# A change to a kernel

A Trainium2 kernel in Tile. Each change is traced through the code before it is run; then its result is given, and at the end why.

## The inputs

From the reference program:

~~~python
D_MODEL = 1024
BATCH = 1
SEQ = 512
DEPTH = 2
GRID_W = 64
CTX_LEN = 256
N_MIXERS = 2
N_POOL_GROUPS = 4
POOL_WINDOWS = (2, 4, 8, 16)
POOL_GROUP_DIM = D_MODEL // N_POOL_GROUPS
HEAD_DIM = 128
N_Q_HEADS = D_MODEL // HEAD_DIM
N_KV_HEADS = 2
Q_PER_KV = N_Q_HEADS // N_KV_HEADS
QKV_DIM = (N_Q_HEADS + 2 * N_KV_HEADS) * HEAD_DIM
ROPE_THETA = 10000.0
Q_BLOCK = 128
D_FF = 4 * D_MODEL
N_MOD = 6
EPS = 1e-6
N_POOL_LAYERS = (DEPTH + 1) // 2
N_ATTN_LAYERS = DEPTH // 2
kernel_name = 'hybrid_pool_attn_dit_block'
_drawn_inputs = setup_inputs
def setup_inputs(seed: int = 0) -> dict:
    key = jax.random.key(seed)
    ks = jax.random.split(key, 20)
    f32 = jnp.float32
    nrm = lambda k, shape: jax.random.normal(k, shape, f32)
    gain = lambda k, shape: 1.0 + 0.05 * nrm(k, shape)
    return {
        'x': nrm(ks[0], (BATCH, SEQ, D_MODEL)),
        'c': nrm(ks[1], (BATCH, D_MODEL)),
        'ctx': nrm(ks[2], (BATCH, CTX_LEN, D_MODEL)),
        'c_ctx': nrm(ks[3], (D_MODEL,)),
        'w_ada': nrm(ks[4], (DEPTH, D_MODEL, N_MOD * D_MODEL)) * (0.5 * D_MODEL ** -0.5),
        'b_ada': 0.01 * nrm(ks[5], (DEPTH, N_MOD * D_MODEL)),
        'g_mix_pre': gain(ks[6], (DEPTH, D_MODEL)),
        'g_mix_post': gain(ks[7], (DEPTH, D_MODEL)),
        'g_mlp_pre': gain(ks[8], (DEPTH, D_MODEL)),
        'g_mlp_post': gain(ks[9], (DEPTH, D_MODEL)),
        'w_pool': nrm(ks[10], (N_POOL_LAYERS, N_POOL_GROUPS, POOL_GROUP_DIM, POOL_GROUP_DIM)) * POOL_GROUP_DIM ** -0.5,
        'pool_scale': 1.0 + 0.1 * nrm(ks[11], (N_POOL_LAYERS, D_MODEL)),
        'w_qkv': nrm(ks[12], (N_ATTN_LAYERS, D_MODEL, QKV_DIM)) * D_MODEL ** -0.5,
        'g_q': gain(ks[13], (N_ATTN_LAYERS, HEAD_DIM)),
        'g_k': gain(ks[14], (N_ATTN_LAYERS, HEAD_DIM)),
        'w_o': nrm(ks[15], (N_ATTN_LAYERS, D_MODEL, D_MODEL)) * D_MODEL ** -0.5,
        'w_mlp_in': nrm(ks[16], (DEPTH, D_MODEL, D_FF)) * D_MODEL ** -0.5,
        'w_mlp_out': nrm(ks[17], (DEPTH, D_FF, D_MODEL)) * D_FF ** -0.5,
    }
def setup_inputs(seed=0):
    import zlib
    import numpy as np
    out = dict(_drawn_inputs(seed))
    spreads = {}
    factors = {'g_mix_pre': 3.306, 'g_mix_post': 2.891, 'g_mlp_post': 2.846, 'g_q': 8.0, 'g_k': 8.0}
    for name, (base, spread) in spreads.items():
        noise = np.random.default_rng([zlib.crc32(name.encode()), seed]).standard_normal(out[name].shape)
        drawn = base * np.exp(spread * noise) if base else spread * noise
        out[name] = __import__('jax').numpy.asarray(drawn.astype(out[name].dtype))
    for name, factor in factors.items():
        out[name] = (out[name] * factor).astype(out[name].dtype)
    return out
~~~

## The kernel

This version passes the check below. Parts that the changes do not touch are left out, as marked.

~~~python
from contextlib import ExitStack
import numpy as np
import concourse.bass as bass
from concourse import mybir
from concourse._compat import with_exitstack
from concourse.masks import make_identity
F32 = mybir.dt.float32
F32R = mybir.dt.float32r
BF16 = mybir.dt.bfloat16
AF = mybir.ActivationFunctionType
ALU = mybir.AluOpType
AX = mybir.AxisListType
PSUM = bass.MemoryType.PSUM
P = 128
D = 1024
KT = D // P
LAT = 512
CTX = 256
TOK = LAT + CTX
NL = LAT // P
NT = TOK // P
# ... lines 22 to 27 left out
HALO = 8
BW = P + 2 * HALO
SEGS = ((0, LAT), (LAT, CTX))
SH1, SC1, GT1, SH2, SC2, GT2 = range(6)
TC_OPTS = dict(schedule_with_timeline_sim=True)
class Steps:
    def __init__(self):
        self.items = []
    def at(self, t, fn, *args):
        self.items.append((t, len(self.items), fn, args))
    def run(self):
        for _, _, fn, args in sorted(self.items, key=lambda z: z[:2]):
            fn(*args)
@with_exitstack
def backbone(ctx: ExitStack, tc, x, c, ctx_in, c_ctx, w_ada, b_ada, g_mix_pre, g_mix_post,
             g_mlp_pre, g_mlp_post, w_pool, pool_scale, w_qkv, g_q, g_k, w_o, w_mlp_in,
             w_mlp_out, rope, band, out):
    nc = tc.nc
    sy, ve, sc, gp, te = nc.sync, nc.vector, nc.scalar, nc.gpsimd, nc.tensor
    const = ctx.enter_context(tc.tile_pool(name="const", bufs=1))
# ... lines 48 to 52 left out
    def residents(stack):
        pool = stack.enter_context(tc.tile_pool(name="residents", bufs=1, side="right"))
        return (pool.tile([P, NT, D], F32, name="xr"), pool.tile([P, 2, D], F32, name="gate"),
                pool.tile([P, D], BF16, name="junk"))
    xr, gate, junk = residents(held[0])
    psA = ctx.enter_context(tc.tile_pool(name="psA", bufs=2, space=PSUM))
    psB = ctx.enter_context(tc.tile_pool(name="psB", bufs=4, space=PSUM))
    spill = ctx.enter_context(tc.tile_pool(name="spill", bufs=1, space=bass.MemoryType.DRAM)).tile([P, NT, D], F32, name="spill")
    acc = const.tile([P, NT * D], F32, name="acc")
# ... lines 62 to 64 left out
    cond = const.tile([P, KT, 32], F32, name="cond")
    sel = const.tile([P, 32], F32, name="sel")
    mods = [const.tile([P, 48, 2], F32, name=f"mods{i}") for i in range(2)]
    avec = [[const.tile([P, KT, 2], F32, name=f"avec{i}{s}") for s in range(2)] for i in range(2)]
    nhalf = const.tile([P, 4], F32, name="nhalf")
    grow = const.tile([P, 2, HD], F32, name="grow")
    ra = const.tile([P, 2 * KT * TOK], F32R, name="ra")
# ... lines 72 to 77 left out
    def open_units():
# ... lines 79 to 81 left out
        unit.extend(units[:, 4096 * i: 4096 * (i + 1)] for i in range(2))
    hH = ra[:, 0:KT * TOK].rearrange("p (k n) -> p k n", n=TOK)
    hL = ra[:, KT * TOK:].rearrange("p (k n) -> p k n", n=TOK)
    accv = acc.rearrange("p (t n) -> p t n", n=D)
    def raw_load(src, width, pool=None):
        t = (pool or pools[0]).tile([P, 2048], F32, tag="raw", name="raw")
        d = sy.dma_start(t.rearrange("p (a b) -> p a b", b=width), src)
        if pinned[0]:
            tc.keep_in_program_order(d)
        return t
    def work_tile():
        return tmp.tile([P, D], F32, tag="t", name="work")
    def sm_tile(tag):
        return small.tile([P, 8], F32, tag=tag, name=tag, bufs=2 if tag == "gc" else 8)
    def split_halves(raw, hi, lo):
        for q in range(2):
            z = slice(1024 * q, 1024 * q + 1024)
            sc.copy(hi[:, z], raw[:, z])
            ve.tensor_tensor(out=lo[:, z], in0=raw[:, z], in1=hi[:, z], op=ALU.subtract)
    def split(raw, hi, lo, pin=False, pool_hi=False, pool_lo=False, q=None):
        if q is not None:
            raw, hi, lo = (z[:, 512 * q:512 * q + 512] for z in (raw, hi, lo))
        a = gp.tensor_copy(hi, raw) if pool_hi else sc.copy(hi, raw)
        if pin:
            tc.keep_in_program_order(a)
        b = (gp if pool_lo else ve).tensor_tensor(out=lo, in0=raw, in1=hi, op=ALU.subtract)
        if pin:
            tc.keep_in_program_order(b)
    HALVES, THIRDS = ((0, 512), (512, 512)), ((0, 512), (512, 256), (768, 256))
    class Ring:
        def __init__(self, slots, halves=False):
            self.slots, self.n, self.halves = slots, 0, halves
        def load(self, src, width, pin=False, wait=None):
            raw = raw_load(src, width, rawp)
# ... lines 116 to 120 left out
            elif wait is None:
                split(raw, hi, lo, pin)
            else:
                wait.append((raw, hi, lo))
            f = lambda a: a.rearrange("p (k n) -> p k n", n=width)
            return f(hi), f(lo)
    def mean_square(src, ss, n):
        sc.activation(junk[:, 0:src.shape[-1]], src, AF.Square, scale=float(D) ** -0.5, accum_out=ss[:, n:n + 1])
        sc.activation(ss[:, n + 4:n + 5], ss[:, n:n + 1], AF.Identity, bias=ss[:, n + 3:n + 4] if n else eps)
    def rstd(ss, parts):
        r = sm_tile("rs")
        gp.tensor_tensor(out=r[:, 0:1], in0=ss[:, parts + 3:parts + 4], in1=nhalf[:, 0:1], op=ALU.pow)
        return r
    def row_rstd(src):
        ss = sm_tile("ss")
        mean_square(src, ss, 0)
        return rstd(ss, 1)
    make_identity(nc, ident)
    onesr = const.tile([P, 2], F32R, name="onesr")
    ve.memset(nhalf, -0.5)
# ... lines 141 to 146 stand in the diff
    row = lambda a: a.rearrange("l (r p) -> (l r) p", p=P)
    xt = x.rearrange("b (t p) d -> p (b t) d", p=P)
    ct = ctx_in.rearrange("b (t p) d -> p (b t) d", p=P)
    xload = lambda t: sy.dma_start(xr[:, t, :], xt[:, t, :] if t < NL else ct[:, t - NL, :])
# ... lines 151 to 166 stand in the diff
    pp = psB.tile([P, 512], F32, tag="b", name="pp")
    te.transpose(pp[:, 128:256], pr2, ident)
    te.transpose(pp[:, 0:128], pr1, ident)
    ve.tensor_reduce(out=sel, in_=ident.rearrange("p (j c) -> p c j", c=32), axis=AX.X, op=ALU.add)
    sc.activation(cond[:, :, 0:2].rearrange("p k c -> p c k"),
# ... lines 172 to 177 stand in the diff
        nk = 2048 // width
# ... lines 179 to 202 stand in the diff
                         in1=cols[:, i * 48 + at: i * 48 + at + w].unsqueeze(2).broadcast_to([P, w, nc_]),
                         op=ALU.add)
        if m in (SC1, SC2):
            s = 0 if m == SC1 else 1
            g0 = 96 + s * 16 + i * KT + 2 * j
            ve.scalar_tensor_tensor(out=avec[i][s][:, 2 * j:2 * j + w, 0:nc_], in0=mods[i][:, at:at + w, 0:nc_],
                                    scalar=1.0,
                                    in1=cols[:, g0:g0 + w].unsqueeze(2).broadcast_to([P, w, nc_]),
                                    op0=ALU.add, op1=ALU.mult)
    def ada_sum(i, m, j, nc_, part):
        raw = raw_load(w_ada[i, :, m * D + j * 256: m * D + (j + 1) * 256]
                       .rearrange("(k p) n -> p k n", p=P), 256).rearrange("p (k n) -> p k n", n=256)
        rows = []
        for c in range(nc_):
            r = small.tile([P, 256], F32, tag="rows", name="rows", bufs=3)
            z = ve.tensor_scalar(out=r, in0=raw[:, 0, :], scalar1=cond[:, 0, c:c + 1], scalar2=None, op0=ALU.mult)
            rows.append(r)
            tc.keep_in_program_order(z)
        for k in range(1, KT):
            for c, r in enumerate(rows):
                ve.scalar_tensor_tensor(out=r, in0=raw[:, k, :], scalar=cond[:, k, c:c + 1], in1=r,
                                        op0=ALU.mult, op1=ALU.add)
        for c, r in enumerate(rows):
            ve.transpose(raw[:, c, :], r)
        ve.tensor_reduce(out=part.rearrange("p (c g) -> p c g", c=nc_),
                         in_=raw[:, 0:nc_, :].rearrange("p c (g q) -> p c g q", q=32), axis=AX.X, op=ALU.add)
    def ada_fin(i, m, parts, nc_):
        n = 4 * nc_
        ps = psB.tile([P, 512], F32, tag="b", name="psada")
        stale[0] = 4
        for a in range(4):
            te.matmul(ps[32 * a:32 * a + 32, 0:2 * n], sel,
                      parts.rearrange("p (u c b a) -> p a u b c", c=nc_, b=2, a=4)[:, a], start=True, stop=True)
        ada_out(i, m, 0, ps[:, 0:2 * n], nc_, 8)
    def gate_cols(i, m, ci):
        gc = sm_tile("gc")
        g0 = (0 if m == GT1 else 16) + i * KT
        z = ve.tensor_tensor(out=gc, in0=mods[i][:, m * KT:(m + 1) * KT, ci], in1=gpc[:, g0:g0 + KT],
                         op=ALU.mult)
        if (i, m) == (1, GT2):
            tc.keep_in_program_order(z)
        return gc
    def gate_rows(i, m, ci):
        gc = gate_cols(i, m, ci)
        for h in range(2):
            ps = psB.tile([P, 512], F32, tag="b", name="psg")
            for k in range(4):
                te.matmul(ps[:, k * P:(k + 1) * P], gc[:, 4 * h + k:4 * h + k + 1].broadcast_to([P, P]), ident,
                          start=True, stop=True)
            sc.copy(gate[:, ci, 512 * h:512 * h + 512], ps)
    def gate_diag(i, m, ci, to=None):
        to = ci if to is None else to
        gc = gate_cols(i, m, ci)
        gh = small.tile([P, 2, KT], F32R, tag="gh", name="gh", bufs=2)
        ve.tensor_copy(gh[:, 0, :], gc)
        ve.tensor_tensor(out=gh[:, 1, :], in0=gc, in1=gh[:, 0, :], op=ALU.subtract)
        dg = [tmp.tile([P, KT, P], F32R, tag="t", name="diag") for _ in range(2)]
        for z, d in enumerate(dg):
            ve.tensor_tensor(out=d, in0=ident.unsqueeze(1).broadcast_to([P, KT, P]),
                             in1=gh[:, z, :].unsqueeze(2).broadcast_to([P, KT, P]), op=ALU.mult)
        for h in range(2):
            ps = psB.tile([P, 512], F32, tag="b", name="psg")
            for z, d in enumerate(dg):
                te.matmul(ps, onesr[:, 0:1].broadcast_to([P, P]), d[:, 4 * h:4 * h + 4, :], start=(z == 0), stop=(z == 1))
            sc.copy(gate[:, to, 512 * h:512 * h + 512], ps)
    slot = [0] * NL + [1] * (NT - NL)
    def gated(t, dst, src, n0, n1, pool=False):
        return (gp if pool else ve).tensor_tensor(out=dst[:, n0:n1], in0=src, in1=gate[:, slot[t], n0:n1], op=ALU.mult)
    def residual(t, y, n0=0, n1=D):
        ve.scalar_tensor_tensor(out=xr[:, t, n0:n1], in0=y[:, n0:n1], scalar=rs[t][:, 0:1],
                                in1=xr[:, t, n0:n1], op0=ALU.mult, op1=ALU.add)
    def scaled(dst, t, r):
        ve.tensor_scalar(out=dst, in0=xr[:, t, :], scalar1=r[:, 0:1], scalar2=None, op0=ALU.mult)
    def modulated_pair(t, i, s, hi, lo, works, wide, fine, on_act):
# ... lines 277 to 279 left out
        else:
            place, split2 = lambda z, ks: z[:, ks, slice(t * P, (t + 2) * P)], lambda z: z
        ci = 0 if t < NL else 1
        sh = (SH1, SH2)[s] * KT
        pss = []
        for q in range(4):
            if not wide:
                ps = psB.tile([P, 2, 256], F32, tag="b", name="psx")
            elif q % 2 == 0:
                both = psA.tile([P, 4, 256], F32, tag="a", name="psx")
            if wide:
                ps = both[:, 2 * (q % 2):2 * (q % 2) + 2, :]
            for kk in range(2):
                k = 2 * q + kk
                for u in range(2):
                    te.transpose(ps[:, kk, u * P:(u + 1) * P], works[u][:, k * P:(k + 1) * P], ident)
            pss.append(ps)
        for q in range(4):
            h = works[q // 2][:, 512 * (q % 2):512 * (q % 2) + 512].rearrange("p (k n) -> p k n", n=256)
            for kk in range(2):
                k = 2 * q + kk
                sa, b = avec[i][s][:, k, ci:ci + 1], mods[i][:, sh + k, ci:ci + 1]
                if not on_act[k]:
                    ve.tensor_scalar(out=h[:, kk, :], in0=pss[q][:, kk, :], scalar1=sa, scalar2=b,
                                     op0=ALU.mult, op1=ALU.add)
                else:
                    sc.activation(h[:, kk, :], pss[q][:, kk, :], AF.Identity, scale=sa, bias=b)
            if fine:
                ks = slice(2 * q, 2 * q + 2)
                sc.copy(place(hi, ks), split2(h))
                ve.tensor_tensor(out=place(lo, ks), in0=split2(h), in1=place(hi, ks), op=ALU.subtract)
            elif q % 2:
                ks = slice(2 * q - 2, 2 * q + 2)
                h = works[q // 2].rearrange("p (k n) -> p k n", n=256)
                sc.copy(place(hi, ks), split2(h))
                ve.tensor_tensor(out=place(lo, ks), in0=split2(h), in1=place(hi, ks), op=ALU.subtract)
    gflat = gate.rearrange("p a n -> p (a n)")
    bands = gflat[:, 0:12 * BW].rearrange("p (v g n) -> p v g n", v=3, g=4)
    edges = gflat[:, 12 * BW:12 * BW + 64].rearrange("p (v g n) -> p v g n", v=2, g=4)
    for v, c in ((0, HALO), (1, P)):
# ... lines 320 to 341 stand in the diff
    def rows_b(t):
        scaled(accv[:, t, :], t, rs[t])
    def centred(k):
        for ci, (t0, ln) in enumerate(SEGS):
            sa = avec[0][0][:, k, ci:ci + 1]
            d = accv[:, t0 // P:(t0 + ln) // P, k * P:(k + 1) * P]
            hi, lo = (z[:, k, t0:t0 + ln].rearrange("p (t n) -> p t n", n=P) for z in (hH, hL))
            sc.activation(hi, d, AF.Copy, scale=sa)
            ve.scalar_tensor_tensor(out=lo, in0=d, scalar=sa, in1=hi, op0=ALU.mult, op1=ALU.subtract)
    def clipped():
        w = work_tile()
        for ci, (t0, ln) in enumerate(SEGS):
            ends = lambda z: z[:, :, t0:t0 + ln].rearrange("p k (a n) -> p k a n", n=HALO)[:, :, 0:ln // HALO:ln // HALO - 1, :]
            h = w[:, 128 * ci:128 * ci + 128].rearrange("p (k v n) -> p k v n", k=KT, v=2)
            e = w[:, 256 + 128 * ci:384 + 128 * ci].rearrange("p (k v n) -> p k v n", k=KT, v=2)
            ve.tensor_tensor(out=e.rearrange("p k v n -> p k (v n)"), in0=wsum,
                             in1=mods[0][:, SH1 * KT:SH1 * KT + KT, ci:ci + 1].broadcast_to([P, KT, 2 * HALO]),
                             op=ALU.mult)
            ve.tensor_tensor(out=h, in0=ends(hH), in1=ends(hL), op=ALU.add)
            ve.tensor_tensor(out=h, in0=h, in1=e, op=ALU.add)
            ve.tensor_copy(ends(hH), h)
            ve.tensor_tensor(out=ends(hL), in0=h, in1=ends(hH), op=ALU.subtract)
    wpH, wpL = rb[:, 0:2048], rb[:, 2048:4096]
    wp3H = wpH.rearrange("p (k n) -> p k n", n=256)
    wp3L = wpL.rearrange("p (k n) -> p k n", n=256)
    pw = []
    def pool_weights():
# ... lines 369 to 378 stand in the diff
        pss = [pp_[:, 0, :], pp_[:, 1, :]]
        for g in range(4):
            seq = [(a, b, k) for k in (2 * g, 2 * g + 1) for a, b in ((hH, wp3H), (hH, wp3L), (hL, wp3H))]
            for n, (a, b, k) in enumerate(seq):
                te.matmul(pss[g // 2][:, (g % 2) * 256:(g % 2 + 1) * 256], a[:, k, sl], b[:, k, :],
                          start=(n == 0), stop=(n == len(seq) - 1))
        mix[t] = pp_
    def pool_ms(t):
        ss = sm_tile("ss")
        for q in range(2):
            mean_square(mix[t][:, q], ss, q)
        rs[t] = rstd(ss, 2)
    def pool_b(t):
        for q in range(2):
            gated(t, accv[:, t, :], mix[t][:, q], 512 * q, 512 * q + 512)
    def norm_r(t, half=False):
        y = yg.pop(t, accv[:, t, :])
        for h in range(2 if half else 1):
            residual(t, y, *((512 * h, 512 * h + 512) if half else (0, D)))
    def norm_s(t, half=False):
# ... lines 399 to 401 left out
        ss = sm_tile("ss")
# ... lines 403 to 405 left out
    def norm_c(t, act, pool):
        r = rs[t][:, 0:1]
        if act:
            sc.activation(accv[:, t, :], xr[:, t, :], AF.Copy, scale=r)
        else:
            (gp if pool else ve).tensor_scalar(out=accv[:, t, :], in0=xr[:, t, :], scalar1=r, scalar2=None,
                                               op0=ALU.mult)
    turned = {}
    def turn_c(t, act):
# ... lines 415 to 420 left out
        else:
            ve.tensor_scalar(out=d, in0=xr[:, t, :], scalar1=r, scalar2=None, op0=ALU.mult)
    accp = acc.rearrange("p (q k n) -> p q k n", q=NT // 2, n=256)
    def turn_pair(q, on_act):
        src = turned.pop(q)
        for kk in range(4):
            ps = psB.tile([P, 2, 256], F32, tag="b", name="psx")
            for k in range(2):
                for u in range(2):
                    te.transpose(ps[:, k, u * P:(u + 1) * P], src[:, D * u + (2 * kk + k) * P:D * u + (2 * kk + k + 1) * P],
                                 ident)
            (sc.copy if on_act[kk] else ve.tensor_copy)(accp[:, q, 2 * kk:2 * kk + 2, :], ps)
    def modulated(k, on_act):
        for ci, qs in enumerate((slice(0, 2), slice(2, 3))):
            h = accp[:, qs, k, :]
            sa, b = avec[0][1][:, k, ci:ci + 1], mods[0][:, SH2 * KT + k, ci:ci + 1]
            if on_act:
                sc.activation(h, h, AF.Identity, scale=sa, bias=b)
            else:
                ve.tensor_scalar(out=h, in0=h, scalar1=sa, scalar2=b, op0=ALU.mult, op1=ALU.add)
        place = lambda z: z[:, k].rearrange("p (h q n) -> p q h n", h=2, n=P)
        h = accp[:, :, k, :].rearrange("p q (h n) -> p q h n", n=P)
        sc.copy(place(hH), h)
        ve.tensor_tensor(out=place(hL), in0=h, in1=place(hH), op=ALU.subtract)
    def norm_pair(t, i, s, hi, lo, wide, fine, on_act):
        modulated_pair(t, i, s, hi, lo, [accv[:, t, :], accv[:, t + 1, :]], wide, fine, on_act)
# ... lines 447 to 454 left out
    class Inner:
        def __init__(self, g, w, aH, aL, hid, chunks_of, ntok):
            self.w, self.a, self.ntok = w, (aH, aL), ntok
            self.hid = hid and [z.rearrange("p (f n) -> p f n", n=ntok) for z in hid]
            self.chunks, self.pieces = chunks_of(g)
            self.ps = {}
        def part(self, c, f, ks=range(KT)):
            (wH, wL), (aH, aL) = self.w, self.a
            if f not in self.ps:
                self.ps[f] = psA.tile([P, 2, 512], F32, tag="a", name="psin")
            ps, fs = self.ps[f], slice(f * P, (f + 1) * P)
            for k in ks:
                for n, (w, a) in enumerate(((wH, aH), (wH, aL), (wL, aH))):
                    for bank, o, t0, ln in self.chunks[c]:
                        te.matmul(ps[:, bank, o:o + ln], w[:, k, fs], a[:, k, t0:t0 + ln],
                                  start=(k == 0 and n == 0), stop=(k == KT - 1 and n == 2))
        def relu(self, f):
            r = work_tile()[:, 0:self.ntok]
            for b0, nb, ln, t0 in self.pieces:
                sc.activation(r[:, t0:t0 + nb * ln].rearrange("p (b n) -> p b n", n=ln),
                              self.ps[f][:, b0:b0 + nb, 0:ln], AF.Relu)
            return r
# ... lines 477 to 486 stand in the diff
                    self.part(c, f)
                if f and between:
                    between()
                self.square(f)
    ring = Ring(unit)
    place_of = [(t % 2) * 3 + t // 2 for t in range(NT)]
    HN = TOK // 2
    quad = lambda z, u, h: [z[:, 4 * u + k, HN * h:HN * h + HN] for k in range(4)]
    A11, A12, A21, A22 = ((quad(hH, u, h), quad(hL, u, h)) for h in range(2) for u in range(2))
    S = {}
    def sums():
        for t in (1, 2, 0, 3, 4, 5):
            tc.keep_in_program_order(sy.dma_start(spill[:, t], xr[:, t]))
# ... lines 500 to 502 left out
        f, parts[0] = pool.tile([P, 8520], F32R, name="sums"), pool.tile([P, 192], F32, name="parts")
        u = unit[0]
        n4 = 4 * HN
        at = {1: (f[:, 0:n4], f[:, n4:2 * n4]), 2: (f[:, 2 * n4:3 * n4], f[:, 3 * n4:4 * n4]),
              4: (u[:, 0:n4], u[:, n4:2 * n4])}
        k4 = lambda z: [z[:, HN * k:HN * k + HN] for k in range(z.shape[-1] // HN)]
        for n, (hi, lo) in at.items():
            S[n] = k4(hi), k4(lo)
        h3, l3 = f[:, 4 * n4:5 * n4], [u[:, 2 * n4:2 * n4 + 2 * HN], f[:, 5 * n4:5 * n4 + 2 * HN]]
        S[3] = k4(h3), [z for x in l3 for z in k4(x)]
        src = acc.rearrange("p (q u k h n) -> p u h k q n", u=2, k=4, h=2, n=P)
        def put(n, j, a, b, op):
            hs = slice(2 * HN * j, 2 * HN * j + 2 * HN)
            wide = lambda z: z.rearrange("p (k q n) -> p k q n", k=2, n=P)
            w = work_tile()[:, 0:2 * HN]
# ... lines 518 to 520 left out
            sc.copy(hi, w)
            ve.tensor_tensor(out=lo, in0=w, in1=hi, op=ALU.subtract)
            return wide(w)
        for j in range(2):
            a11, a21, a12, a22 = (src[:, u, h, 2 * j:2 * j + 2] for u in range(2) for h in range(2))
            w1 = put(1, j, a21, a22, ALU.add)
            w2 = put(2, j, w1, a11, ALU.subtract)
            put(4, j, a12, w2, ALU.subtract)
            put(3, j, a11, a21, ALU.subtract)
    def weights_sums(g):
# ... lines 531 to 534 left out
        def put(reg, src, n):
            hi, lo = reg[:, 0:n], reg[:, n:2 * n]
            sc.copy(k4(hi), src)
            ve.tensor_tensor(out=k4(lo), in0=src, in1=k4(hi), op=ALU.subtract)
# ... lines 539 to 541 left out
        tt = work_tile()
        t1, t2 = k4(tt[:, 0:512]), k4(tt[:, 512:1024])
        ve.tensor_tensor(out=t1, in0=b12, in1=b11, op=ALU.subtract)
        ve.tensor_tensor(out=t2, in0=b22, in1=t1, op=ALU.subtract)
        T1, T2 = put(unit[1][:, 2048:4096], k4(tt), 1024)
        tu = work_tile()
        ve.tensor_tensor(out=k4(tu[:, 0:512]), in0=b22, in1=b12, op=ALU.subtract)
        ve.tensor_tensor(out=k4(tu[:, 512:1024]), in0=b21, in1=t2, op=ALU.subtract)
        def put3(m0, nm, src):
            hi, lo = (z[:, 0:4, HN + P * m0:HN + P * (m0 + nm)].rearrange("p k (m n) -> p m k n", n=P) for z in (hH, hL))
            sc.copy(hi, src)
            ve.tensor_tensor(out=lo, in0=src, in1=hi, op=ALU.subtract)
            return [tuple([z[:, m, k] for k in range(4)] for z in (hi, lo)) for m in range(nm)]
        T3, T4 = put3(0, 2, tu.rearrange("p (m k n) -> p m k n", m=2, n=P))
        B22, = put3(2, 1, b22.unsqueeze(1))
        return [(B11, A11), (T1, S[1]), (T2, S[2]), (B21, A12), (T3, S[3]), (B22, S[4]), (T4, A22)]
    class Seven:
        def __init__(self, products, hid):
            self.products = products
            self.a, self.ntok = (hH, hL), TOK
            self.hid = [z.rearrange("p (f n) -> p f n", n=TOK) for z in hid]
        def chain(self, bank, n, start, stop):
            (wH, wL), (aH, aL) = self.products[n]
            for k in range(4):
                for m, (w, a) in enumerate(((wH, aH), (wH, aL), (wL, aH))):
                    te.matmul(bank, w[k], a[k], start=start and k == 0 and m == 0, stop=stop and k == 3 and m == 2,
                              skip_group_check=True)
        def run(self, between=None):
            px, py = (psA.tile([P, 2, 512], F32, tag="a", name="psin") for _ in range(2))
            a, b, c, e = px[:, 0, 0:HN], px[:, 1, 0:HN], py[:, 0, 0:HN], py[:, 1, 0:HN]
            r0, r1 = (work_tile()[:, 0:TOK] for _ in range(2))
            self.chain(a, 0, True, False)
            sc.copy(b, a)
            self.chain(e, 1, True, True)
            sc.copy(r1[:, 0:HN], e)
            self.chain(a, 2, False, False)
            sc.copy(c, a)
# ... lines 579 to 590 left out
            for f, r in enumerate((r0, r1)):
                sc.activation(r, r, AF.Square)
                sc.copy(hi[:, f, :], r)
                ve.tensor_tensor(out=lo[:, f, :], in0=r, in1=hi[:, f, :], op=ALU.subtract)
    def w_in(i, g, rg, pin=False, wait=None):
        return rg.load(w_mlp_in[i, :, g * 256:(g + 1) * 256].rearrange("(k p) n -> p k n", p=P), 256, pin, wait)
    def w_out(i, g, rg, pin=False):
        return rg.load(w_mlp_out[i, g * 256:(g + 1) * 256, :].rearrange("(k p) n -> p k n", p=P), D, pin)
    st = Steps()
    for t in range(NT):
        st.at([2.965, 5.5, 6.559, 8.059, 9.559, 12.094][t], rows_a, t)
        st.at([5.159, 8.462, 12.185, 11.882, 11.6, 13.1][t], rows_b, t)
    def ada_units(m, c0, width, times, fin):
# ... lines 604 to 622 stand in the diff
    raws = []
    st.at(58.95, lambda: first.append(Inner(0, w_in(0, 0, ring, False, raws), hH, hL, hids0[0], chunks0, TOK)))
    for q in range(4):
        st.at(61 + q, lambda q: split(*raws[0], False, False, False, q), q)
    st.at(66.95, open_units)
    order = (1, 2, 0, 3, 4, 5)
    for n, t in enumerate(order):
        p = [31.5, 34.7, 47.3, 50.4, 53.5, 56.6][n]
        y = [43.5, 44.5, 51.5, 54.6, 57.7, 60.8][n]
        st.at(p, pool_a, t)
        st.at(p + 3, pool_ms, t)
        st.at(y, pool_b, t)
# ... lines 635 to 639 left out
    for k in range(KT):
# ... lines 641 to 646 left out
    def out_mm(i, parts, t, cols=HALVES):
        at_ = place_of[t] if i == 0 else t
        ts_ = slice(at_ * P, (at_ + 1) * P)
        seeded[t] = i == 0 and parts[0][0] > 0 and len(parts) == 1 and t in (1, 4) and stale[0] <= 0
        stale[0] -= 2
        pss = [psB.tile([P, 512], F32, tag="b", name="pso") for _ in cols]
        if seeded[t]:
            for (c0, w), ps in zip(cols, pss):
                sc.copy(ps, accv[:, t, c0:c0 + w])
        seq = [(a, f, w) for (_, (hi, lo), (wH, wL)) in parts for f in range(2)
               for a, w in ((hi, wH), (hi, wL), (lo, wH))]
        order = [(n, h) for n in range(len(seq)) for h in range(len(cols))]
        if len(parts) > 1:
            order.sort(key=lambda z: (z[0] >= (9 if cols == HALVES else 0), z[1]))
        for n, h in order:
            a, f, w = seq[n]
            te.matmul(pss[h][:, 0:cols[h][1]], a[:, f, ts_], w[:, f, cols[h][0]:sum(cols[h])],
                      start=(n == 0 and not seeded[t]), stop=(n == len(seq) - 1), skip_group_check=seeded[t])
        pso[t] = pss
    def out_ev(i, parts, t, cols=HALVES):
# ... lines 667 to 673 stand in the diff
                ve.tensor_tensor(out=d, in0=d, in1=ps[:, 0:w], op=ALU.add)
    def finish(i, parts, order, last, also=()):
        st = Steps()
        for z in also:
            st.at(*z)
        for n, t in enumerate(order):
            cols = THIRDS if (i, t) == (1, NL - 1) else HALVES
            st.at(5.2 * n, out_mm, i, parts, t, cols)
            st.at(5.2 * n + 5.2, out_ev, i, parts, t, cols)
            last(st, n, t)
        st.run()
    def mlp0(inner, hids, order, extra, mid, last, before_last):
        aH, aL = inner.a
        one = lambda z: Ring([z], True)
# ... lines 688 to 692 left out
        for g in range(NG - 1):
# ... lines 694 to 704 left out
            else:
                for t in range(NT):
# ... lines 707 to 710 left out
    def mlp1(inner, last):
        nonlocal xr, gate, junk
        for t in range(NL):
            sy.dma_start(spill[:, t], xr[:, t])
# ... lines 715 to 727 left out
        M = [accv[:, 4:6, 0:512], accv[:, 2:4, 512:1024], accv[:, 0:2, 0:512], accv[:, 2:4, 0:512],
             m7, accv[:, 4:6, 512:1024], accv[:, 0:2, 512:1024]]
        operand = [0, 1, 2, 3, 4, 0, 1]
        def put(slot_, src, pin=False):
            hi, lo = slot_
            for z in (sc.copy(hi, src), ve.tensor_tensor(out=lo, in0=src, in1=hi, op=ALU.subtract)):
                if pin:
                    tc.keep_in_program_order(z)
        def both(n, a, b, op, pin=False):
            w = h2(work_tile()[:, 0:n])
            z = ve.tensor_tensor(out=w, in0=a, in1=b, op=op)
            if pin:
                tc.keep_in_program_order(z)
# ... lines 741 to 745 left out
        def squares(inner, q):
            for f in range(2):
                inner.part(len(inner.chunks) - 1, f)
                sc.activation(F[:, q, f, :], inner.relu(f), AF.Square)
            return F[:, q, :, 0:256], F[:, q, :, 256:512]
        def product(n, first_):
            (aH, aL), (wH, wL) = X[operand[n]], W[n]
            for t in range(2):
                ps = psB.tile([P, 512], F32, tag="b", name="pso")
                seq = [(a[:, f, t * P:t * P + P], w[:, f, :]) for f in range(2) for a, w in ((aH, wH), (aH, wL), (aL, wH))]
                for m, (a, w) in enumerate(seq):
                    te.matmul(ps, a, w, start=(m == 0), stop=(m == len(seq) - 1))
                if first_:
                    sc.copy(M[n][:, t], ps)
# ... lines 760 to 765 left out
        for p in range(NG // 2 - 1):
            put(W[0], b11, p == 0)
            put(W[1], both(1024, b22, b12, ALU.subtract, p == 0), p == 0)
# ... lines 769 to 771 left out
            put(X[1], both(512, a11, a21, ALU.subtract))
            t1 = both(1024, b12, b11, ALU.subtract, p == 0)
            t2 = both(1024, b22, t1, ALU.subtract, p == 0)
            put(W[4], t1, p == 0)
            t4 = both(1024, t2, b21, ALU.subtract, p == 0)
# ... lines 777 to 783 left out
            w1 = both(512, a21, a22, ALU.add)
# ... lines 785 to 788 left out
            w2 = both(512, w1, a11, ALU.subtract)
            put(X[0], w2)
            product(1, p == 0)
            put(X[1], both(512, a12, w2, ALU.subtract))
# ... lines 793 to 801 left out
        for q in range(2):
# ... lines 803 to 807 left out
            wo_.append((hi, lo))
# ... lines 809 to 811 left out
        for q in range(2):
            last_.append(inner_of(NG - 2 + q, half_(4 + q)))
            last_[q].run()
            if q == 0:
# ... lines 816 to 820 left out
                add(m4, m7_, m4, ALU.subtract)
                add(m7_, m7_, m5)
        closing.close()
        xr, gate, junk = residents(ctx)
        for t in range(NL):
            sy.dma_start(xr[:, t], spill[:, t])
        finish(1, [(NG - 2 + q, last_[q].hid, wo_[q]) for q in range(2)], range(NL), last, ((5.1, gate_diag, 1, GT2, 0),))
    dual = [(0, GT2, 2), (1, SC1, 2), (1, SH1, 2)]
    lone = [(1, m, 1) for m in (GT1, SC2, SH2)]
    work, due = [], []
    for n in range(12):
        work.append((*dual[n // 4], n % 4, 64 * (n // 4 % 2)))
        work.append((*lone[n // 4], n % 4, 128 + 32 * (n // 4 % 2)))
    def ada_step():
# ... lines 835 to 837 left out
        if work:
            i, m, nc_, j, at = work.pop(0)
            ada_sum(i, m, j, nc_, parts[0][:, at + 8 * nc_ * j:at + 8 * nc_ * j + 8 * nc_])
            if j == 3:
                due.append((2, i, m, parts[0][:, at:at + 32 * nc_], nc_))
    def mid0(g):
        if g:
            ada_step()
    def head_gains():
        sy.dma_start(grow[:, 0, :], g_q[0].partition_broadcast(P))
        sy.dma_start(grow[:, 1, :], g_k[0].partition_broadcast(P))
        ve.tensor_scalar(out=grow[:, 0, :], in0=grow[:, 0, :], scalar1=float(HD) ** -0.5, scalar2=None, op0=ALU.mult)
    def extra0(g):
        if g == 1:
            pinned[0] = False
        if g == 4:
            head_gains()
# ... lines 855 to 861 stand in the diff
    vL = rb[:, 4608:6144].rearrange("p (t n) -> p t n", n=256)
    q32 = acc[:, 0:NL * D].rearrange("p (t n) -> p t n", n=D)
    tabs = acc[:, 4 * D:6 * D].rearrange("p (w s t n) -> p w s t n", w=2, s=2, t=NL)
    swap = lambda a, o: a.rearrange("p (h o d) -> p h o d", o=2, d=32)[:, :, o, :]
    def rope_load():
        ropes = rope.rearrange("s (t p) n -> p s t n", p=P)
        for w in range(2):
            for s in range(2):
                sy.dma_start(tabs[:, w, s], ropes[:, s])
    def rope_tables():
        for w in (1, 0):
            g = grow[:, w, :]
            ve.tensor_tensor(out=tabs[:, w, 0], in0=tabs[:, w, 0],
                             in1=g.unsqueeze(1).broadcast_to([P, NL, HD]), op=ALU.mult)
            for o in range(2):
                d = tabs[:, w, 1].rearrange("p t (h o d) -> p t h o d", o=2, d=32)[:, :, :, o, :]
                ve.tensor_tensor(out=d, in0=d, in1=swap(g, 1 - o).unsqueeze(1).broadcast_to([P, NL, 2, 32]),
                                 op=ALU.mult)
    b3 = lambda a: a.rearrange("p (h d) -> p h d", d=HD)
    def project(t, ws):
        ps = psB.tile([P, 512], F32, tag="b", name="psq")
        sl = slice(t * P, (t + 1) * P)
        for k in range(KT):
            wH, wL = ws[k // 4]
            for n, (a, w) in enumerate(((hH, wH), (hH, wL), (hL, wH))):
                te.matmul(ps, a[:, k, sl], w[:, k % 4, :], start=(k == 0 and n == 0),
                          stop=(k == KT - 1 and n == 2))
        return ps
    def head_rstd(ps, nh):
        ss, ms, r = sm_tile("ss"), sm_tile("ms"), sm_tile("rs")
        for h in range(nh):
            sc.activation(junk[:, 0:HD], ps[:, h * HD:(h + 1) * HD], AF.Square, accum_out=ss[:, h:h + 1])
        gp.tensor_scalar(out=ms[:, 0:nh], in0=ss[:, 0:nh], scalar1=1.0 / HD, scalar2=EPS, op0=ALU.mult, op1=ALU.add)
        gp.tensor_tensor(out=r[:, 0:nh], in0=ms[:, 0:nh], in1=nhalf[:, 0:nh], op=ALU.pow)
        return r
    def head_norm(ps, r, nh, w, t, out_):
        n = nh * HD
        kn = work_tile()
        a = kn[:, 0:n]
        ve.tensor_tensor(out=b3(a), in0=b3(ps[:, 0:n]), in1=r[:, 0:nh].unsqueeze(2).broadcast_to([P, nh, HD]),
                         op=ALU.mult)
        if t >= NL:
            ve.tensor_tensor(out=b3(out_), in0=b3(a), in1=grow[:, w, :].unsqueeze(1).broadcast_to([P, nh, HD]),
                             op=ALU.mult)
            return
        b = kn[:, 512:512 + n]
        for o in range(2):
            s4 = lambda z, q: z.rearrange("p (h e o d) -> p h e o d", e=2, o=2, d=32)[:, :, :, q, :]
            ve.tensor_tensor(out=s4(b, o), in0=s4(a, 1 - o),
                             in1=swap(tabs[:, w, 1, t, :], o).unsqueeze(1).broadcast_to([P, nh, 2, 32]),
                             op=ALU.mult)
        ve.tensor_tensor(out=b3(a), in0=b3(a), in1=tabs[:, w, 0, t, :].unsqueeze(1).broadcast_to([P, nh, HD]),
                         op=ALU.mult)
        ve.tensor_tensor(out=out_, in0=a, in1=b, op=ALU.add)
    chunks, qring, raw0 = {}, [], []
    def w_chunk(ch, kk, wait=None, pin=False):
        chunks.setdefault(ch, []).append(
            qring[0].load(w_qkv[0, 512 * kk:512 * kk + 512, 512 * ch:512 * ch + 512]
                      .rearrange("(k p) n -> p k n", p=P), 512, pin, wait))
    pj = {}
    def norm_a(t, cols=HALVES):
        ss = sm_tile("ss")
        for n, (c0, w) in enumerate(cols):
            mean_square(accv[:, t, c0:c0 + w], ss, n)
        rs[t] = rstd(ss, len(cols))
    def norm_g(t, pool=False, cols=HALVES):
        yg[t] = work_tile()
        for c0, w in cols:
            z = gated(t, yg[t], accv[:, t, c0:c0 + w], c0, c0 + w, pool)
            if cols == THIRDS:
                tc.keep_in_program_order(z)
    def kv_a(t):
        pj[t] = project(t, chunks[2])
    def kv_e(t):
        ps = pj[t]
        sc.copy(vH[:, t, :], ps[:, 256:512])
        ve.tensor_tensor(out=vL[:, t, :], in0=ps[:, 256:512], in1=vH[:, t, :], op=ALU.subtract)
        pj[t] = ps, head_rstd(ps, NKV)
    def kv_b(t):
        ps, r = pj[t]
# ... lines 942 to 944 left out
    def kv_c(t):
        kf = pj[t]
        pk = psB.tile([P, 512], F32, tag="b", name="pk")
        for h in range(NKV):
            te.transpose(pk[:, h * P:(h + 1) * P], kf[:, h * HD:(h + 1) * HD], ident)
        pk3 = pk[:, 0:256].rearrange("p (h n) -> p h n", n=P)
        sl = slice(t * P, (t + 1) * P)
        sc.copy(kTH[:, :, sl], pk3)
        ve.tensor_tensor(out=kTL[:, :, sl], in0=pk3, in1=kTH[:, :, sl], op=ALU.subtract)
# ... lines 954 to 956 left out
        ps = pj[ch, t]
        pj[ch, t] = ps, head_rstd(ps, 4)
    def q_b(ch, t):
        ps, r = pj[ch, t]
        head_norm(ps, r, 4, 0, t, q32[:, t, 512 * ch:512 * ch + 512])
    def last0(st, n, t):
# ... lines 963 to 974 left out
        if t < NL:
# ... lines 976 to 980 left out
        if n == 5:
            st.at(18.4, rope_load)
            st.at(18.4, rope_tables)
            st.at(5.5, lambda: split(*raw0[0], True, False, True))
            raws = []
            st.at(31.3, w_chunk, 2, 1, raws)
            st.at(31.3, lambda: split(*raws[0], False, False, True, 0))
            st.at(31.301, lambda: split(*raws[0], False, False, True, 1))
            st.at(31.302, lambda: split(*raws[0], False, False, True, 2))
            st.at(31.303, lambda: split(*raws[0], False, True, False, 3))
            st.at(52, w_chunk, 0, 0, raws)
            st.at(52.01, lambda: split(*raws[1], True, False, False))
            st.at(61, w_chunk, 0, 1, raws)
            st.at(61.01, lambda: split(*raws[2], True, False, False))
            st.at(61.1, w_chunk, 1, 0, raws)
            st.at(61.11, lambda: split(*raws[3], True, False, False))
            st.at(83, w_chunk, 1, 1, raws)
            st.at(83.01, lambda: split(*raws[4], True, False, False))
            attention(st, 102.5, 2.7)
            output(st, 102.5 + 2.7 * 43.691)
    def before0():
        nonlocal xr, gate, junk
        S["held"].close()
        xr, gate, junk = residents(held[1])
        gate_diag(0, GT2, 0)
        gate_diag(0, GT2, 1)
        for t in (4, 5, 0, 1, 2, 3):
            sy.dma_start(xr[:, t], spill[:, t])
        qring.append(Ring([unit[0], unit[2], unit[1]]))
# ... lines 1010 to 1015 left out
    pTH = unit[2][:, 0:NT * LAT].rearrange("p (s n) -> p s n", n=LAT)
    pTL = unit[1][:, 0:NT * LAT].rearrange("p (s n) -> p s n", n=LAT)
    pbuf = lambda i: (xr[:, 4, 0:TOK], xr[:, 5, 0:TOK], gate[:, 1, 0:TOK], acc[:, 4 * D:4 * D + TOK])[i]
    aring = Ring([ra[:, 8192:12288], unit[0], unit[1], unit[2]])
    def wo_unit(ch, kk, wait=None):
# ... lines 1021 to 1030 left out
        ve.tensor_tensor(out=qL, in0=pq, in1=qH, op=ALU.subtract)
    def s_scores(i):
# ... lines 1033 to 1035 left out
        ps = psA.tile([P, 2, 512], F32, tag="a", name="pss")
# ... lines 1037 to 1042 left out
        sm = sm_tile("sm")
        ve.tensor_reduce(out=sm[:, 0:1], in_=v, axis=AX.XY, op=ALU.max, negate=True)
# ... lines 1045 to 1047 left out
    def s_norm(i):
        sm, p = smx[i], pbuf(i % 4)
# ... lines 1050 to 1054 left out
    def s_turn(i):
        _, t = steps[i]
# ... lines 1057 to 1078 left out
        ve.tensor_tensor(out=oL[:, h, qs], in0=po[:, 0:256], in1=oH[:, h, qs], op=ALU.subtract)
# ... lines 1080 to 1092 left out
        for c0, width in attn_cols(ch, t):
# ... lines 1094 to 1104 left out
        for n, ((c0, width), ps) in enumerate(zip(attn_cols(ch, t), ps1[t])):
# ... lines 1106 to 1111 left out
        at = lambda i, fn, *args: st.at(base + unit_t * i, fn, *args)
# ... lines 1113 to 1125 left out
        for kk in range(2):
# ... lines 1127 to 1137 left out
        at = lambda i, fn, *args: st.at(base + i, fn, *args)
# ... lines 1139 to 1182 left out
def _pool_bands():
# ... lines 1184 to 1198 left out
    bands = np.concatenate([inner, edges], axis=1).astype(np.float32)
    sums = bands[:, 4 * BW:].astype(np.float64).sum(0).reshape(2, 4, HALO).transpose(1, 0, 2)
    sums = np.broadcast_to(np.repeat(sums, 2, axis=0).reshape(1, -1), (P, 16 * KT)).astype(np.float32)
# ... lines 1202 to 1217 left out
~~~

## The check

Each version is built for the chip and then run in the instruction-level simulator with its race detector on. The run must end, and the outputs must be finite and agree with the reference within bounds. A version can fail by a data race, a semaphore race, a deadlock, NaN or inf, wrong values, a read of memory that it has not written, or a refusal by the build. The simulator fills memory that was never written with NaN and refuses most reads of bytes that still belong to an earlier tile. Tile gives a tile its slot at its first write; tiles of one tag take their slots in the order in which the code first writes them, while other ready work may be reordered; a deadlock over slots is found when the kernel is built.

## Change 1, to the kernel above

~~~diff
--- before.py
+++ after.py
@@ -141,6 +141,7 @@
     ve.memset(eps, EPS)
     ve.memset(cond, 0.0)
     ve.tensor_scalar(out=onesr, in0=ident[:, 0:2], scalar1=0.0, scalar2=1.0, op0=ALU.mult, op1=ALU.add)
+    sc.activation(sm_tile("sm")[:, 7:8], nhalf[:, 0:1], AF.Silu)
     pr1 = work_tile()[:, 0:P]
     pr2 = work_tile()[:, 0:P]
     ve.memset(pr2, 0.0)
@@ -151,16 +152,16 @@
     xload(0)
     sy.dma_start(pr2[32:40, :], row(c))
     sy.dma_start(pr2[40:48, :], c_ctx.rearrange("(r p) -> r p", p=P))
+    sy.dma_start(gate.rearrange("p a n -> p (a n)")[:, 8 * BW:12 * BW + 64], band[:, 0:4 * BW + 64])
     xload(1)
     sy.dma_start(pr2[0:16, :], row(g_mix_post))
     sy.dma_start(pr2[16:32, :], row(g_mlp_post))
     xload(2)
-    sy.dma_start(gate.rearrange("p a n -> p (a n)")[:, 8 * BW:12 * BW + 64], band[:, 0:4 * BW + 64])
+    sy.dma_start(pr1[0:96, :], row(b_ada))
     xload(3)
-    sy.dma_start(pr1[0:96, :], row(b_ada))
     sy.dma_start(pr1[96:112, :], row(g_mix_pre))
+    sy.dma_start(pr1[112:128, :], row(g_mlp_pre))
     xload(4)
-    sy.dma_start(pr1[112:128, :], row(g_mlp_pre))
     xload(5)
     wsum = grow.rearrange("p a n -> p (a n)")[:, 0:16 * KT].rearrange("p (k n) -> p k n", k=KT)
     sy.dma_start(wsum, band[:, 4 * BW + 64:].rearrange("p (k n) -> p k n", k=KT))
@@ -172,6 +173,10 @@
                   pp[:, 160:176].rearrange("p (c k) -> p c k", k=KT), AF.Silu)
     ve.tensor_copy(cols, pp[:, 0:128])
     ve.tensor_copy(gpc, pp[:, 128:160])
+    half_sel = mods[1].rearrange("p a c -> p (a c)")[:, 0:64].rearrange("p (h n) -> p h n", h=2)
+    ve.memset(half_sel, 0.0)
+    for h in range(2):
+        ve.tensor_copy(half_sel[64 * h:64 * h + 64, h, :], sel[64 * h:64 * h + 64, :])
     parts, seeded, stale = {}, {}, [0]
     adaps = {}
     def ada_mm(i, m, c0, width, u):
@@ -179,24 +184,25 @@
         raw = raw_load(w_ada[i, u * nk * P:(u + 1) * nk * P, m * D + c0:m * D + c0 + width]
                        .rearrange("(k p) n -> p k n", p=P), width).rearrange("p (k n) -> p k n", n=width)
         if u == 0:
-            adaps[i, m, c0] = [psB.tile([P, 512], F32, tag="b", name="psada") for _ in range(width // 512)]
+            adaps[i, m, c0] = psB.tile([P, 512], F32, tag="b", name="psada")
+        ps = adaps[i, m, c0]
         for kk in range(nk):
             k = u * nk + kk
-            q = 32 * (k % 4)
-            for h, ps in enumerate(adaps[i, m, c0]):
+            for h in range(width // 512):
+                q = 32 * (h * nk + kk)
                 te.matmul(ps[q:q + 32, :], cond[:, k, :], raw[:, kk, 512 * h:512 * h + 512],
-                          start=(k < 4), stop=(k >= 4), skip_group_check=True)
+                          start=(u == 0), stop=(k >= KT - nk), skip_group_check=True)
     def ada_sel(i, m, c0, width):
-        pss = adaps.pop((i, m, c0))
-        rows = work_tile()[:, 0:width]
-        for h, ps in enumerate(pss):
-            ve.transpose(rows[:, 512 * h:512 * h + 512], ps)
-        nb = width // P
+        ps = adaps.pop((i, m, c0))
+        rows = work_tile()[:, 0:512]
+        ve.transpose(rows, ps)
         v = rows.rearrange("p (b a x) -> p a x b", a=4, x=32)[:, :, 0:2, :]
+        n, nb = width // 512, width // P
         for a in range(4):
-            te.matmul(pss[0][32 * a:32 * a + 32, 0:2 * nb].rearrange("p (b c) -> p c b", c=2), sel, v[:, a],
-                      start=True, stop=True)
-        ada_out(i, m, c0 // 256, pss[0][:, 0:2 * nb], 2, nb)
+            for h in range(n):
+                te.matmul(ps[32 * a:32 * a + 32, 8 * h:8 * h + 8].rearrange("p (b c) -> p c b", c=2),
+                          half_sel[:, h, :] if n == 2 else sel, v[:, a], start=True, stop=True)
+        ada_out(i, m, c0 // 256, ps[:, 0:2 * nb], 2, nb)
     def ada_out(i, m, j, ps, nc_, w=2):
         at = m * KT + 2 * j
         ve.tensor_tensor(out=mods[i][:, at:at + w, 0:nc_], in0=ps.rearrange("p (b c) -> p b c", c=nc_),
@@ -320,22 +326,31 @@
         ve.tensor_copy(bands[:, v], bands[:, 2])
         ve.tensor_copy(bands[:, v, :, c:c + HALO], edges[:, v])
     means = {}
-    def mean_mm(k):
+    def mean_mm(k, q, narrow=False):
         g = k // 2
-        ps = psA.tile([P, 2, 512], F32, tag="a", name="psm")
-        for q, n in ((0, NL), (1, NT - NL)):
-            for i in range(n):
-                v = 0 if i == 0 else (1 if i == n - 1 else 2)
-                lo = max(i * P - HALO, 0)
-                hi = min((i + 1) * P + HALO, n * P)
-                c0 = lo - (i * P - HALO)
-                te.matmul(ps[:, q, lo:hi], accv[:, q * NL + i, k * P:(k + 1) * P],
-                          bands[:, v, g, c0:c0 + hi - lo], start=(i == 0), stop=(i == n - 1),
-                          skip_group_check=True)
-        means[k] = ps
+        if q == 0:
+            if narrow:
+                means[k] = [psB.tile([P, 512], F32, tag="b", name="psm") for _ in range(2)]
+            else:
+                both = psA.tile([P, 2, 512], F32, tag="a", name="psm")
+                means[k] = [both[:, z, :] for z in range(2)] + [both]
+        n = (NL, NT - NL)[q]
+        for i in range(n):
+            v = 0 if i == 0 else (1 if i == n - 1 else 2)
+            lo = max(i * P - HALO, 0)
+            hi = min((i + 1) * P + HALO, n * P)
+            c0 = lo - (i * P - HALO)
+            te.matmul(means[k][q][:, lo:hi], accv[:, q * NL + i, k * P:(k + 1) * P],
+                      bands[:, v, g, c0:c0 + hi - lo], start=(i == 0), stop=(i == n - 1),
+                      skip_group_check=True)
     def mean_ev(k, on_act):
-        (sc.copy if on_act else ve.tensor_copy)(accv[:, :, k * P:(k + 1) * P],
-                                                means.pop(k).rearrange("p q (t n) -> p (q t) n", n=P)[:, 0:NT, :])
+        ps, d = means.pop(k), accv[:, :, k * P:(k + 1) * P]
+        tiles = lambda z: z.rearrange("p (t n) -> p t n", n=P)
+        if len(ps) == 3:
+            (sc.copy if on_act else ve.tensor_copy)(d, ps[2].rearrange("p q (t n) -> p (q t) n", n=P)[:, 0:NT, :])
+        else:
+            sc.copy(d[:, 0:NL], tiles(ps[0]))
+            ve.tensor_copy(d[:, NL:NT], tiles(ps[1][:, 0:CTX]))
     rs, mix, yg, first = {}, {}, {}, []
     def rows_a(t):
         rs[t] = row_rstd(xr[:, t, :])
@@ -369,10 +384,15 @@
         wraw = raw_load(w_pool[0].rearrange("g (k p) n -> p (g k) n", p=P), 256)
         pscale = rawp.tile([P, 2048], F32, tag="raw", name="pscale")[:, 0:D]
         sy.dma_start(pscale, pool_scale[0].partition_broadcast(P))
-        w4 = wraw.rearrange("p (g k n) -> p g k n", k=2, n=256)
-        ve.tensor_tensor(out=w4, in0=w4, in1=pscale.rearrange("p (g n) -> p g n", n=256).unsqueeze(2)
-                         .broadcast_to([P, 4, 2, 256]), op=ALU.mult)
-        pw.append((wraw, wpH, wpL))
+        pw.extend((wraw, pscale))
+    def pool_split(g):
+        z = slice(512 * g, 512 * g + 512)
+        wraw, pscale = pw
+        w4 = wraw[:, z].rearrange("p (k n) -> p k n", n=256)
+        ve.tensor_tensor(out=w4, in0=w4, in1=pscale[:, 256 * g:256 * g + 256].unsqueeze(1).broadcast_to([P, 2, 256]),
+                         op=ALU.mult)
+        sc.copy(wpH[:, z], wraw[:, z])
+        ve.tensor_tensor(out=wpL[:, z], in0=wraw[:, z], in1=wpH[:, z], op=ALU.subtract)
     def pool_a(t):
         sl = slice(t * P, (t + 1) * P)
         pp_ = psA.tile([P, 2, 512], F32, tag="a", name="pspool")
@@ -477,10 +497,9 @@
         def square(self, f):
             hi, lo = self.hid
             r = self.relu(f)
-            q = work_tile()[:, 0:self.ntok]
-            sc.activation(hi[:, f, :], r, AF.Square)
-            ve.tensor_tensor(out=q, in0=r, in1=r, op=ALU.mult)
-            ve.tensor_tensor(out=lo[:, f, :], in0=q, in1=hi[:, f, :], op=ALU.subtract)
+            sc.activation(r, r, AF.Square)
+            sc.copy(hi[:, f, :], r)
+            ve.tensor_tensor(out=lo[:, f, :], in0=r, in1=hi[:, f, :], op=ALU.subtract)
         def run(self, between=None):
             for f in range(2):
                 for c in range(len(self.chunks)):
@@ -604,19 +623,21 @@
         for u, t in enumerate(times):
             st.at(t, ada_mm, 0, m, c0, width, u)
         st.at(fin, ada_sel, 0, m, c0, width)
-    st.at(13.5, pool_weights)
-    st.at(17, lambda: split(*pw[0], False, False, False))
-    ada_units(SC1, 0, 512, (18.3, 21), 21.5)
-    ada_units(SC1, 512, 512, (23.7, 26.4), 26.9)
+    ada_units(SC1, 0, 512, (14, 17), 17.1)
+    st.at(17.2, pool_weights)
+    ada_units(SC1, 512, 512, (23.7, 26.4), 26.5)
     ada_units(GT1, 0, 1024, (29.1, 31.8, 33, 35), 35.1)
     ada_units(SH1, 0, 1024, (39.9, 42.6, 45.3, 47), 47.1)
     ada_units(SC2, 0, 1024, (50.7, 53.4, 56.1, 58.8), 58.9)
     ada_units(SH2, 0, 512, (64.2, 66.9), 66.91)
     ada_units(SH2, 512, 512, (66.92, 66.93), 66.94)
     for k in range(KT):
-        st.at(13.2 + 1.75 * k, mean_mm, k)
-        st.at(14.5 + 1.75 * k, mean_ev, k, k % 2 == 0)
-        st.at([22.2, 23.2, 24.2, 25.2, 28, 29, 30, 31][k], centred, k)
+        st.at([12.5, 12.6, 12.7, 17, 18.7, 20.4, 22.1, 23.8][k], mean_mm, k, 0, k == 2)
+        st.at([13.2, 13.3, 13.4, 17.01, 18.71, 20.41, 22.11, 23.81][k], mean_mm, k, 1)
+        st.at([15, 15.5, 16, 18.5, 20.2, 21.9, 23.6, 25.3][k], mean_ev, k, k % 2 == 0)
+        st.at([20, 21, 22, 23, 28, 29, 30, 31][k], centred, k)
+    for g in range(4):
+        st.at([24, 25, 27, 28][g], pool_split, g)
     for c in range(2):
         st.at(43 + .1 * c, gate_rows, 0, GT1, c)
     st.at(47.2, clipped)
@@ -667,7 +688,7 @@
         for (c0, w), ps in zip(cols, pso[t]):
             d = accv[:, t, c0:c0 + w]
             if parts[0][0] == 0:
-                ve.tensor_copy(d, ps)
+                sc.copy(d, ps)
             elif seeded[t]:
                 sc.copy(d, ps)
             else:
@@ -855,7 +876,7 @@
         if g:
             ada_step()
         if g == 2:
-            sc.activation(sm_tile("sm")[:, 7:8], nhalf[:, 0:1], AF.Exp)
+            tc.keep_in_program_order(sc.activation(sm_tile("sm")[:, 7:8], nhalf[:, 0:1], AF.Exp))
     kTH = rb[:, 0:1536].rearrange("p (h n) -> p h n", n=TOK)
     kTL = rb[:, 1536:3072].rearrange("p (h n) -> p h n", n=TOK)
     vH = rb[:, 3072:4608].rearrange("p (t n) -> p t n", n=256)
~~~

### Trace

1. Hunks in order.
- H1: warm-up Silu into `sm_tile("sm")[:, 7:8]` from `nhalf`.
- H2: startup DMAs reordered (band into `gate`, `pr1` rows).
- H3: `half_sel`, an alias of `mods[1]` columns 0:64; memset and two copies from `sel`.
- H4: `ada_mm` uses one psB tile (tag "b") with new quadrant and start flags; `ada_sel` transposes 512 columns and selects with `half_sel` or `sel`.
- H5: `mean_mm` split by `q`; k=2 takes two psB tiles, the others psA tag "a"; `mean_ev` follows.
- H6: `pool_weights` keeps `wraw` and `pscale` (tag "raw"); new `pool_split` writes `wpH`, `wpL`.
- H7: `Inner.square` squares in place.
- H8: new step times.
- H9: `out_ev` copy moves to ScalarE.
- H10: Exp warm-up pinned.

2. H1. `ve.memset(nhalf, -0.5)` stands above, so the read is of written bytes. The tile is written and never read, then released.

3. H2. All DMAs still precede `te.transpose(pp..., pr2)` and the `bands` copies in program order. Destinations are disjoint: `pr2` rows 0:16, 16:32, 32:48; `pr1` rows 0:96, 96:112, 112:128.

4. H3. `mods[1]` is 48×2 = 96 floats per partition, so 0:64 fits as [2, 32]. The memset writes all of it. Copy h=0 covers partitions 0:64 and h=1 covers 64:128, with input and output on the same start partition. Is it overwritten before its last use? The last width-1024 `ada_sel` is SC2 at 58.9. `mods[1]` is written by `ada_out(1, ...)` from `ada_fin`, driven by `ada_step` in the MLP. That comes later in program order, and Tile tracks the write-after-read on the tile.

5. H4, `ada_mm`, width 512: nk=4, h=0 only.
- u=0: kk=0..3, q=0,32,64,96, start True.
- u=1: k=4..7, same q, start False, stop since k≥4.

This is the old mapping q=32·(k%4).

Width 1024: nk=2, q=32·(2h+kk).
- u=0: k=0 writes q=0 (h=0) and q=64 (h=1); k=1 writes q=32 and q=96; all start.
- u=1,2: accumulate.
- u=3: k=6,7 stop.

Does one start clear another group's bits? The Trainium skill, "PSUM — Partial Sum Buffer", says a start clears the bank only on the quadrants written, and that groups in different quadrants are independent. Each output is 32 partitions by 512 columns, one full quadrant, so the four groups stay apart. All operands start at partition 0, so these are column tiles of one row tile.

6. H4, `ada_sel`. After the 32×32 transpose, `rows[32Q+r, 128b+32a+x]` holds the partial of quadrant Q for condition x at column 128b+32a+r. `sel[p,c]` is 1 where p%32=c.
- Width 1024: quadrants 0,1 hold the h=0 partials (even k, odd k) and 2,3 hold h=1. `half_sel[:,0]` sums partitions 0:64 and `half_sel[:,1]` sums 64:128, matching.
- The output at partition 32a+r, columns 8h+2b+c, is block 4h+b, condition c. `ada_out` reads `ps[:, 0:16]` as (b c) with w=8, the same order.
- Width 512: columns 0:8, nb=4, `sel` over four quadrants.
- Shapes: `v[:, a]` is [128, 2, 4] and the output is [32, 2, 4].
- The h=1 start clears bits on the h=0 columns but keeps the data, and nothing accumulates there afterwards.
- The matmuls overwrite `ps` only after the transpose, because they read `rows`.

7. H5 and H8, data order.
- `rows_b` t=0..3 run at 5.159, 8.462, 12.185 and 11.882, before q=0 at 12.5.
- t=4 (11.6) and t=5 (13.1) precede q=1 at 13.2.
- q=1 for k=2 is called without `narrow` but uses `means[2][1]`, the second psB tile.
- `mean_ev(k)` writes the column block k of `accv` after both halves of k have read it: k=0 at 15 after 13.2, k=7 at 25.3 after 23.81.
- Narrow eviction: ScalarE reads `ps[0]`, fully written over 0:512. VectorE reads `ps[1][:, 0:256]`, a different bank.
- `centred` follows: k=0 at 20, k=3 at 23 after `ada_sel` 17.1 (avec 0:4); k=4 at 28 after 26.5.

8. psA slots (2). k0 and k1 are written at 12.5 and 12.6, freed at 15 and 15.5. k3 starts at 17 and is freed at 18.5, k4 runs 18.7–20.2, and k7 runs 23.8–25.3. At most two are live, and `pool_a` begins at 31.5.

9. psB slots (4). psm0 is written at 12.7, psm1 at 13.4, psada at 14; the psm pair is freed at 16 and psada at 17.1. Three are live at most, with `pp` already read. Later a 1024 unit holds one slot where it held two, so pressure falls.

10. H6 and H8, "raw" slots. Order of first writes:
- A0 (14), A1 (17), each released by its own matmuls.
- `wraw`, `pscale` (17.2).
- B0 (23.7), B1 (26.4), GT1 units from 29.1.

`wraw` and `pscale` now stay until `pool_split(3)` at 28, where before they were consumed at 13.5 and 17. So B0 needs a slot while both are held, and B1 needs B0's slot or another.

Is there a cycle? `pool_split` reads only `wraw`, `pscale` and `wpH`, and needs nothing from B. With two slots, B0 waits for all four splits. VectorE work depending on B (`ada_sel` at 26.5) stands in program order before splits 2 and 3, but those are ready work and may be moved ahead; they write no pooled tile and are not pinned. `raw_load` pins the DMA only, and A0, A1, `wraw`, B0 in order is consistent with the releases. With three slots the question vanishes. The pool sizes, and whether `pools[0]` is `rawp`, are in left-out lines. No cycle appears in the printed lines.

11. `pool_split` values. `wraw` is laid out (g k n), so slice 512g:512g+512 is group g, two k by 256. `pscale[:, 256g:256g+256]` is broadcast over k, as the old 4-D product did. g=0..3 covers 0:2048 of `wpH` and `wpL`, all before `pool_a` at 31.5. `rb` is defined in left-out lines; the hi/lo writes come from ScalarE and VectorE, which may write SBUF.

12. H7. `r` is an fp32 work tile. Square runs in place, the copy rounds into `hi`, and `lo = r − hi`, so hi+lo ≈ relu². One work tile fewer is taken. The three operations are chained by read-after-write on `r` and `hi`.

13. H9. ScalarE may read PSUM and write `accv`. The read still follows the stop matmul through the tile dependency. The `seeded` path relies on set written-bits in recycled psB banks. The rotation before it changes (fewer psada tiles, two psm tiles), but seeding starts only at g>0, after the g=0 `pso` tiles have written all four banks over 128×512 columns. Later narrow `psada` tiles are covered by `stale[0] = 4`.

14. H10. The pin orders one ScalarE instruction that depends only on `nhalf` and an "sm" slot (8 buffers, two warm-ups before attention). It waits on nothing issued later, so no cycle forms.

15. Weighing. The quadrant remap and the half selection compute the same sums, and PSUM slots stay within their counts. The riskiest new access is the width-1024 selection, closed by `half_sel[64 * h:64 * h + 64, h, :]` matching `q = 32 * (h * nk + kk)`. The remaining risk is a slot deadlock on "raw" from the longer hold of `wraw` and `pscale`; it is only possible, and depends on unseen pool sizes. The version is expected to pass.

Verdict before the run: it passes the check (chance of passing: 77 in 100).

### Result

The version passed the check.

## Why change 1 passed

A near version failed with a data race:

~~~text
PsumBankConflict: PSUM bank conflict (core 0): PE WRITE(psada_335) and the earlier PE WRITE(psada_335) both use PSUM bank 7, partitions 0-31, and nothing orders them: the earlier instruction is PE instruction #139 and engine PE is only synchronized with PE instructions through #138. PSUM collision: two Tensor Engine matmuls from different row tiles (stationary operands at SBUF partitions 0 and 64, tiling mode 64x32) write the same PSUM bank quadrant (partitions 0-31 and 0-31) without ordering. The PE array runs different row tiles of one tiling mode concurrently; on trn2 this is NRT error 1004 (PSUM_COLLISION) at 4 or more fp32 columns per matmul and silently wrong sums at 1-2 columns.
[cut]
~~~

From that version to this one:

~~~diff
--- before.py
+++ after.py
@@ -174,4 +174,8 @@
     ve.tensor_copy(cols, pp[:, 0:128])
     ve.tensor_copy(gpc, pp[:, 128:160])
+    half_sel = mods[1].rearrange("p a c -> p (a c)")[:, 0:64].rearrange("p (h n) -> p h n", h=2)
+    ve.memset(half_sel, 0.0)
+    for h in range(2):
+        ve.tensor_copy(half_sel[64 * h:64 * h + 64, h, :], sel[64 * h:64 * h + 64, :])
     parts, seeded, stale = {}, {}, [0]
     adaps = {}
@@ -197,7 +201,6 @@
         for a in range(4):
             for h in range(n):
-                z = slice(P // n * h, P // n * (h + 1))
                 te.matmul(ps[32 * a:32 * a + 32, 8 * h:8 * h + 8].rearrange("p (b c) -> p c b", c=2),
-                          sel[z], v[z, a], start=True, stop=True)
+                          half_sel[:, h, :] if n == 2 else sel, v[:, a], start=True, stop=True)
         ada_out(i, m, c0 // 256, ps[:, 0:2 * nb], 2, nb)
     def ada_out(i, m, j, ps, nc_, w=2):
~~~

The weakest place was the width-1024 selection in `ada_sel`. `q = 32 * (h * nk + kk)` puts the h=0 partials on partitions 0:64 and h=1 on 64:128, so each h must sum only its half.

The near version sliced for this: `sel[z], v[z, a]` gives z = 0:64 and 64:128. For a=0 both matmuls write `ps[0:32]`, columns 0:8 and 8:16, of one `psada` tile. The message matches: stationary operands at partitions 0 and 64, mode 64x32, bank 7, partitions 0-31; likely the a=0 pair. The Trainium skill, "PSUM — Partial Sum Buffer", agrees with the message: different row tiles may not write one bank together, and disjoint columns do not help.

This version makes the same writes, but `half_sel[:, h, :]` and `v[:, a]` span all 128 partitions from 0, one row tile. The Trainium skill, "TensorE: Matmul & The Clock Gate", says matmuls complete in program order. `ve.memset(half_sel, 0.0)` and the two half copies zero the other half's weights, so the sums are unchanged. At width 512, z was 0:128 and no pair arose. A chip run: not run.

The trace in hindsight. Step 10 is false where it says that the splits "write no pooled tile": `ve.tensor_tensor(out=w4, in0=w4, ...)` in `pool_split` writes into `wraw`, a tile of tag "raw". That tile got its slot at the load, so the splits ask for no new "raw" slot and the step's conclusion stands. Step 6 decided the values, and step 15 named the right access as riskiest, but closed it on the sums only. The row-tile question was asked in step 5 for `ada_mm` ("All operands start at partition 0") and never for `ada_sel`, where the near version broke. Step 10 rested on the left-out pool sizes and a guess about reordering; the pass settles it, as the build found no "raw" slot deadlock. Steps 4 and 11 leaned on left-out lines (the `ada_fin` call, `rb`). Step 13's written-bits argument held in the simulator; on a chip, not run.

To carry over. When several matmuls write one PSUM bank on the same 32 partitions, check the start partition and height of their SBUF operands: slices at 0 and 64 in one tiling mode are different row tiles and, without ordering between them, collide even at disjoint columns. A zero-masked stationary operand over all 128 partitions keeps them in one row tile.
